# A change to a kernel

A Trainium2 kernel in raw Bass. Each change is traced through the code before it is run; then its result is given, and at the end why.

## The inputs

From the reference program:

~~~python
D_MODEL = 1024
BATCH = 1
SEQ = 512
DEPTH = 2
DEC_BATCH = 8
DEC_SEQ = 4
PAST_LEN = 4096
PAGE_SIZE = 128
POOL_WIDTH = 256
POOL_WINDOWS = (2, 4, 8, 16)
POOL_GROUPS = 4
POOL_GROUP_DIM = POOL_WIDTH // POOL_GROUPS
POOL_HIST = max(POOL_WINDOWS) - 1
CONV_WIDTH = 256
CONV_K = 31
CONV_HIST = CONV_K - 1
N_HEADS = 8
QK_NOPE = 64
QK_ROPE = 32
V_HEAD = 64
Q_LORA = 192
KV_LORA = 128
ROPE_BASE = 10000.0
Q_BLOCK = 128
SCONV_WIDTH = 256
SCONV_K = 3
SCONV_HIST = SCONV_K - 1
N_BRANCH = 4
IN_COLS = POOL_WIDTH + 2 * CONV_WIDTH + Q_LORA + KV_LORA + QK_ROPE + 3 * SCONV_WIDTH + N_BRANCH * D_MODEL
N_GROUPS = 4
EXPERTS_PER_GROUP = 4
N_EXPERTS = N_GROUPS * EXPERTS_PER_GROUP
TOP_K = 2
D_FF_EXPERT = 256
ALPHA = (2 * DEPTH) ** 0.25
BETA = (8 * DEPTH) ** -0.25
LN_EPS = 1e-5
RMS_EPS = 1e-6
kernel_name = 'hybrid_pool_conv_mla_shortconv_hmoe_step'
~~~

The reference program's inputs, by name, type and shape:

~~~text
x_prompt: float32 [1, 512, 1024]
x_sample: float32 [8, 4, 1024]
cache_ckv: float32 [2, 320, 128, 128]
cache_krope: float32 [2, 320, 128, 32]
state_pool: float32 [2, 8, 15, 256]
state_conv: float32 [2, 8, 30, 256]
state_sconv: float32 [2, 8, 2, 256]
page_table: int32 [8, 32]
ln1_g: float32 [2, 1024]
ln1_b: float32 [2, 1024]
ln2_g: float32 [2, 1024]
ln2_b: float32 [2, 1024]
w_in: float32 [2, 1024, 5984]
pool_w: float32 [2, 4, 64, 64]
pool_scale: float32 [2, 256]
conv_w: float32 [2, 31, 256]
conv_b: float32 [2, 256]
conv_ln_g: float32 [2, 256]
conv_ln_b: float32 [2, 256]
q_norm_g: float32 [2, 192]
kv_norm_g: float32 [2, 128]
w_uq: float32 [2, 192, 768]
w_uk: float32 [2, 128, 8, 64]
w_uv: float32 [2, 128, 8, 64]
sconv_w: float32 [2, 3, 256]
p_pool: float32 [2, 256, 1024]
p_conv: float32 [2, 256, 1024]
p_attn: float32 [2, 512, 1024]
p_sconv: float32 [2, 256, 1024]
w_o: float32 [2, 1024, 1024]
router_g: float32 [2, 1024, 4]
router_g_b: float32 [2, 4]
router_e: float32 [2, 1024, 16]
router_e_b: float32 [2, 16]
exp_w_gate: float32 [2, 16, 1024, 256]
exp_w_up: float32 [2, 16, 1024, 256]
exp_w_down: float32 [2, 16, 256, 1024]
~~~

## The kernel

This version passes the check below. Parts that the changes do not touch are left out, as marked.

~~~python
from contextlib import ExitStack
import concourse.bass as bass
from concourse import mybir
ALU = mybir.AluOpType
ACT = mybir.ActivationFunctionType
AX = mybir.AxisListType
F32 = mybir.dt.float32
I32 = mybir.dt.int32
P = 128
D = 1024
KD = D // P
SEQ = 512
DB = 8
DS = 4
HP = SEQ // 2
HS = DB * DS // 2
HN = HP + HS
N = 2 * HN
DEPTH = 2
# ... lines 20 to 26 left out
NB = 4
NG, EPG, NE, FF = 4, 4, 16, 256
ALPHA = (2 * DEPTH) ** 0.25
# ... lines 30 to 48 left out
        self.engine, self.sem, self.n = engine, sem, 0
    def step(self, ins):
        ins.then_inc(self.sem, 1)
        self.n += 1
    def settle(self, behind=0):
        if self.n > behind:
            self.engine.wait_ge(self.sem, self.n - behind)
# ... lines 56 to 64 left out
POS_BRANCH = 8
# ... lines 66 to 69 left out
def rows(t, l, tiles):
    return t[bass.ds(l, 1)].rearrange("a (k p) n -> p (a k) n", k=tiles)
def dealt(t, tiles):
    return t.rearrange("a (p k) n -> p (a k) n", k=tiles)
TOKENS = [(i * P, min(P, N - i * P)) for i in range(5)]
ROWS_OF = ((0, 0, HP), (HN, HP, HP))
def load_start(k):
    nc = k.nc
    @nc_block(nc)
    def _(block):
# ... lines 80 to 103 left out
        def _(pool):
# ... lines 105 to 124 stand in the diff
            for u in range(8):
# ... lines 126 to 172 left out
def project(k, l):
    nc, d, ps = k.nc, k.d, k.ps
    @nc_block(nc)
    def _(block):
        @block.sync
        def _(sp):
            one = bass.ds(l, 1)
# ... lines 180 to 189 left out
            for e in range(2):
                dst = k.wuv.rearrange("p (i e) n -> p e i n", e=2)[:, e, :, e * VH:(e + 1) * VH]
                src = d["w_uv"][one].rearrange("a p (i e) n -> (a p) e i n", e=2)[:, e]
                sp.dma_start(dst, src).then_inc(k.s_prm2, 16)
# ... lines 194 to 201 stand in the diff
            sp.dma_start(d["new_conv_sample"][one, :, 0:CONVH - DS], d["state_conv"][one, :, DS:CONVH]).then_inc(k.s_kept, 16)
# ... lines 203 to 205 left out
        def _(act):
            one = bass.ds(l, 1)
            act.dma_start(k.hpool[0:120, :], d["state_pool"][one].rearrange("a b t c -> (a b t) c")).then_inc(k.s_hist, 16)
            for g in range(2):
                act.dma_start(k.hconv[0:120, g, :],
                              d["state_conv"][one, 4 * g:4 * g + 4].rearrange("a b t c -> (a b t) c")).then_inc(k.s_hist, 16)
            act.dma_start(k.hsc[0:16, :], d["state_sconv"][one].rearrange("a b t c -> (a b t) c")).then_inc(k.s_hist, 16)
# ... lines 213 to 219 stand in the diff
            for c in range(2):
                act.dma_start(k.cw[:, c, :], d["conv_w"][one, :, c * P:(c + 1) * P].rearrange("a k p -> p (a k)")).then_inc(k.s_prm, 16)
                act.dma_start(k.sw[:, c, :], d["sconv_w"][one, :, c * P:(c + 1) * P].rearrange("a k p -> p (a k)")).then_inc(k.s_prm, 16)
# ... lines 223 to 304 left out
        def _(dve):
# ... lines 306 to 309 left out
            for c in range(2):
                for src, sums, view, t in ((k.up_p[:, c], k.wp, prompt, POOLH + SEQ), (k.up_s[:, c], k.ws, sample, POOLH + DS)):
                    last, step, i = src, 1, 0
                    for _ in range((2, 4)[c]):
# ... lines 314 to 318 left out
                        keep = {(0, 0): 0, (0, 1): 64, (1, 2): 0, (1, 3): 64}.get((c, i))
# ... lines 320 to 334 left out
            for c in range(2):
                ch.step(v.tensor_tensor(k.glu_p[:, c, CONVH:].rearrange("p (h n) -> p h n", h=2), prompt(k.ga[:, c]), prompt(k.gb[:, c]), ALU.mult))
# ... lines 337 to 343 stand in the diff
            for tap in range(CONVK):
# ... lines 345 to 373 left out
    return sum(name.endswith(engine) for name in B_UNITS[:upto])
def attend_inputs(k, l):
    nc, d, ps = k.nc, k.d, k.ps
    def bank(name):
        return ps[:, 2 * (B_AT[name] % 4):2 * (B_AT[name] % 4) + 2, :]
    def both(name, m=P):
        return bank(name)[0:m, :, 0:HN]
    @nc_block(nc)
    def _(block):
        @block.sync
        def _(sp):
            one = bass.ds(l, 1)
# ... lines 386 to 412 left out
            def take(name):
                act.wait_ge(k.b_mm, B_AT[name] + 1)
# ... lines 415 to 452 left out
            def take(name):
                dve.wait_ge(k.b_mm, B_AT[name] + 1)
# ... lines 455 to 580 left out
        at = bass.IndirectOffsetOnAxis(ap=k.idx[:, row:row + 1], axis=0)
# ... lines 582 to 584 left out
    nc, ps = k.nc, k.ps
# ... lines 586 to 666 left out
    nc, ps = k.nc, k.ps
    KR, S, PT, V, MISC = 2, 3, 5, 6, 7
# ... lines 669 to 769 left out
            def keep(u):
                for b in (0, 2):
                    act.wait_ge(k.d_kt, 4 * u + b + 1)
                    if u >= 2:
                        act.wait_ge(k.d_s, u - 1)
                    s.copy(k.kT[:, u % 2, b, :], ps[:, 0, :]).then_inc(k.d_kcA, 1)
# ... lines 776 to 808 left out
            def keep(u):
                dve.wait_ge(k.d_krt, u + 1)
                if u >= 2:
                    dve.wait_ge(k.d_s, u - 1)
                v.tensor_copy(k.krT[:, u % 2].rearrange("p b n -> p (b n)"), ps[:, KR, :]).then_inc(k.d_krc, 1)
                for b in (1, 3):
                    dve.wait_ge(k.d_kt, 4 * u + b + 1)
                    v.tensor_copy(k.kT[:, u % 2, b, :], ps[:, 1, :]).then_inc(k.d_kcD, 1)
# ... lines 817 to 858 left out
def merge(k, l):
    nc, d, ps = k.nc, k.d, k.ps
# ... lines 861 to 864 left out
    def _(block):
# ... lines 866 to 926 left out
        def _(dve):
            v = nc.vector
            for n, (mp, b, mi) in enumerate(units):
# ... lines 930 to 935 left out
                else:
# ... lines 937 to 944 stand in the diff
    for half in range(2):
# ... lines 946 to 961 stand in the diff
def norm_apply(act, nc, k, s, i, r):
    x = k.x1[0:r, i, :]
    act.wait_ge(s.rs, i + 1)
    nc.scalar.activation(x, x, ACT.Identity, scale=k.rn[0:r, i, 0:1], bias=k.rn[0:r, i, 1:2]).then_inc(s.z, 1)
def experts(k, l, n1, n2):
    nc, d, ps = k.nc, k.d, k.ps
    flat = k.xT.rearrange("p f h n -> p f (h n)")
    merged = k.merged.rearrange("p f h n -> p f (h n)")
    M, U = TILES, NE
# ... lines 971 to 982 stand in the diff
        def _(sp):
            one = bass.ds(l, 1)
            for n, name in enumerate(("ln1_g", "ln1_b")):
# ... lines 986 to 992 stand in the diff
                sp.dma_start(gu[:, 1].rearrange("p (k n) -> p k n", k=KD), dealt(d["exp_w_up"][one, e], KD)).then_inc(k.w_gu[e % 3], 16)
            def down(e):
                _, dn = weights(e)
                sp.dma_start(dn.rearrange("p (j n) -> p j n", j=2), dealt(d["exp_w_down"][one, e], 2)).then_inc(k.w_dn[e % 3], 16)
# ... lines 997 to 999 left out
# ... lines 1000 to 1010 stand in the diff
                down(e)
            sp.wait_ge(k.y_out[0], 16 * (M // 2))
            sp.wait_ge(k.y_out[1], 16 * (M // 2))
            for i, (c, r) in enumerate(TOKENS):
                for n in range(2):
# ... lines 1016 to 1031 stand in the diff
            def scatter(t):
                at = bass.IndirectOffsetOnAxis(ap=k.ids[:, t, 1:2], axis=0)
                pool.indirect_dma_start(k.y_rows, at, k.out[:, t % 2, :], None, bounds_check=2 * N - 1, oob_is_err=False).then_inc(k.y_out[t % 2], 16)
            def chosen_weights(t):
                gu, dn = weights(t)
# ... lines 1037 to 1047 stand in the diff
                    gather(t + 2)
# ... lines 1049 to 1051 left out
                if t >= 1:
# ... lines 1053 to 1058 stand in the diff
            def mix(i):
# ... lines 1060 to 1062 left out
                for f in range(KD):
                    w = slot(k, POS_WO + f // 2, 2, D)
                    for half in range(2):
                        t = m.matmul(ps[0:r, 2 * (i % 2) + half, :], merged[:, f, c:c + r], w[:, f % 2, 512 * half:512 * half + 512],
                                     start=(f == 0), stop=(f == KD - 1))
# ... lines 1068 to 1084 stand in the diff
            for i in range(5):
# ... lines 1086 to 1107 stand in the diff
                if t < U:
                    pe.wait_ge(k.w_gu[t % 3], 32 * (t // 3 + 1))
                else:
                    pe.wait_ge(k.o_in[t % 3][0], 16 * len(range(U + (t - U) % 3, t + 1, 3)))
# ... lines 1112 to 1117 stand in the diff
                    i = m.matmul(ps[:, 6 + t % 2, :], k.xgT[:, t % 2, f, :], gu[:, f], start=(f == 0), stop=(f == KD - 1))
# ... lines 1119 to 1142 left out
            for t in range(M):
# ... lines 1144 to 1147 left out
                    down(t - 1)
# ... lines 1149 to 1155 stand in the diff
                    t = m.transpose(ps[:, 4 + 2 * (i % 2) + f // 4, (f % 4) * P:(f % 4) * P + r], k.x1[0:r, i, f * P:(f + 1) * P], k.ident[0:r, 0:r])
                t.then_inc(n2.t, 1)
# ... lines 1158 to 1195 stand in the diff
                    act.wait_ge(k.m_gu, t - 1)
                s.copy(k.xgT[:, t % 2].rearrange("p (b f) n -> p b (f n)", b=2), ps[:, 4:6, :]).then_inc(k.m_xtc, 1)
# ... lines 1198 to 1203 left out
            for t in range(M):
# ... lines 1205 to 1207 left out
                if t >= 2:
                    act.wait_ge(k.m_h, t - 1)
                s.activation(k.sgf[:, t % 2, :], ps[:, 6 + t % 2, 0:FF], ACT.Silu).then_inc(k.m_sg, 1)
# ... lines 1211 to 1226 stand in the diff
                dve.wait_ge(k.m_wo, i + 1)
                x = k.x1[0:r, i, :]
                v.scalar_tensor_tensor(x.rearrange("p (b n) -> p b n", b=2), x.rearrange("p (b n) -> p b n", b=2), ALPHA,
# ... lines 1230 to 1247 stand in the diff
            step(v.tensor_tensor(k.g1[:], gl, spread(k.gm, T5), ALU.is_equal))
# ... lines 1249 to 1263 stand in the diff
                step(v.tensor_tensor(hot[:], k.es[:], spread(best, T5), ALU.is_equal))
                step(v.tensor_tensor(hot[:], hot[:], k.rank[:, None, :].broadcast_to(T5), ALU.mult))
# ... lines 1266 to 1282 stand in the diff
            dve.wait_ge(k.m_ra, 2)
            step(v.tensor_scalar(b1, k.e2[:], 1.0, None, ALU.add))
# ... lines 1285 to 1320 stand in the diff
                    dve.wait_ge(k.m_ht, t - 1)
# ... lines 1322 to 1328 stand in the diff
                    dve.wait_ge(k.m_dn, t - 1)
                v.tensor_copy(k.hT[:, t % 2].rearrange("p j n -> p (j n)"), ps[:, 2, 0:2 * P]).then_inc(k.m_htc, 1)
# ... lines 1331 to 1335 left out
            for t in range(M):
                hidden(t)
                if t >= 1:
# ... lines 1339 to 1354 stand in the diff
            pool.wait_ge(s, 16 * len(range(i // 4, STEPS, BUFS)))
    first = k.pool_sems[0].num
    pool.dma_reset(range(first, first + len(k.pool_sems)))
    pool.sem_clear(range(first, first + len(k.pool_sems)))
def end_layer(k):
# ... lines 1360 to 1372 left out
    first = k.c_in[0].num
# ... lines 1374 to 1381 stand in the diff
    @nc_block(nc)
# ... lines 1383 to 1393 left out
def build(nc, dram):
# ... lines 1395 to 1397 left out
    with ExitStack() as ctx:
        ctx.enter_context(nc.allow_non_contiguous_dma(reason="small parameters, features onto partitions"))
        def sb(name, shape, dt=F32):
            return ctx.enter_context(nc.sbuf_tensor(name, shape, dt))
        k.ps = ctx.enter_context(nc.psum_tensor("ps", [P, 8, 512], F32))
        k.xT = sb("xT", [P, KD, 2, HN])
# ... lines 1404 to 1408 left out
        k.ident, k.ones, k.rot = sb("ident", [P, P]), sb("ones", [P, P]), sb("rot", [P, P])
# ... lines 1410 to 1415 left out
        k.eps, k.prm, k.cw, k.sw = sb("eps", [P, 2]), sb("prm", [P, 44]), sb("cw", [P, 2, CONVK]), sb("sw", [P, 2, SCK])
        k.wuqn, k.wuqr = sb("wuqn", [P, 2, 512]), sb("wuqr", [P, 2, 256])
        k.wuk, k.wuv, k.poolw = sb("wuk", [P, 512]), sb("wuv", [P, NH, P]), sb("poolw", [P, 2, P])
        k.router, k.rbias = sb("router", [P, KD, NG + NE]), sb("rbias", [P, NG + NE])
        k.tail, k.stail = sb("tail", [CONVH, 3, 256]), sb("stail", [HS, 3, 2, 256])
        k.stat = sb("stat", [P, 2])
        at = 0
        def take(*shape):
            nonlocal at
            size = 1
            for x in shape:
                size *= x
            assert at + size <= ARENA, (at, shape)
            t = arena[:, at:at + size]
            at += size
            if len(shape) == 1:
                return t
            names = "abcd"[:len(shape)]
            return t.rearrange(f"p ({' '.join(names)}) -> p {' '.join(names)}", **dict(zip(names, shape)))
        k.xin, k.xins = take(4, D), take(2, D)
        at = 0
# ... lines 1437 to 1441 left out
        at = shared
        k.lat = take(NH, 2, HN)
        queries = at
        k.sqq, k.sqk, k.sqc = take(2, 2, HN), take(2, HN), take(2, 2, HN)
        k.rq, k.rk, k.rc = take(2, HN), take(2, HN), take(2, HN)
        at = queries
# ... lines 1448 to 1451 left out
        at = shared
# ... lines 1453 to 1456 left out
        k.ga, k.gb, k.cg, k.hh, k.cv = (take(2, 2, HN) for _ in range(5))
        k.kcat = take(3, 2, 2, HS)
        assert at <= work
        at = work + 4 * 2 * HN
        k.hpool, k.hconv, k.hsc = take(256), take(2, 256), take(256)
        at = work
        k.prob, k.probT = take(3, 512), take(2, 512)
        k.mx, k.nm, k.sm, k.rs = (take(32) for _ in range(4))
        at = work
# ... lines 1466 to 1468 left out
        at = queries
# ... lines 1470 to 1472 left out
        at = queries
# ... lines 1474 to 1498 stand in the diff
        k.down_table = d["exp_w_down"].rearrange("l e (p j) n -> (l e p) (j n)", j=2)
# ... lines 1500 to 1504 left out
        k.layer_sems = []
        def layer(name):
            k.layer_sems.append(sem(name))
            return k.layer_sems[-1]
        k.s_const, k.s_set, k.s_xt, k.s_xc, k.s_idx, k.s_rows, k.z_out = sem("s_const"), sem("s_set"), sem("s_xt"), sem("s_xc"), sem("s_idx"), sem("s_rows"), sem("z_out")
        k.s_x = [sem(f"s_x{i}") for i in range(5)]
        k.w_free = layer("w_free")
        k.s_hist, k.s_prm, k.s_prm2, k.s_out, k.s_kept = layer("s_hist"), layer("s_prm"), layer("s_prm2"), layer("s_out"), layer("s_kept")
# ... lines 1513 to 1521 left out
        k.d_pn, k.d_pnt, k.d_pnc, k.d_pvn, k.d_fin = layer("d_pn"), layer("d_pnt"), layer("d_pnc"), layer("d_pvn"), layer("d_fin")
# ... lines 1523 to 1529 stand in the diff
        k.m_xt, k.m_xtc, k.m_gu, k.m_sg, k.m_h = layer("m_xt"), layer("m_xtc"), layer("m_gu"), layer("m_sg"), layer("m_h")
# ... lines 1531 to 1534 left out
# ... lines 1535 to 1549 stand in the diff
# ... lines 1550 to 1568 left out
def constants():
# ... lines 1570 to 1573 left out
    pos = np.concatenate([half, np.concatenate([HP + np.arange(HP), past + np.arange(HS) % DS])])
# ... lines 1575 to 1617 left out
~~~

## The check

Each version is built for the chip and then run in the instruction-level simulator with its race detector on. The run must end, and the outputs must be finite and agree with the reference within bounds. A version can fail by a data race, a semaphore race, a deadlock, NaN or inf, wrong values, a read of memory that it has not written, or a refusal by the build. The simulator fills memory that was never written with NaN and refuses most reads of bytes that still belong to an earlier tile.

## Change 1, to the kernel above

~~~diff
--- before.py
+++ after.py
@@ -105,20 +105,21 @@
             for i, (t, v) in enumerate(((k.ones, 1.0), (k.eps[:, 0:1], LN_EPS), (k.eps[:, 1:2], RMS_EPS),
                                         (k.wuv, 0.0), (k.poolw, 0.0))):
                 pool.memset(t if i in (1, 2) else t[:], v).then_inc(k.s_set, 1)
-            pool.memset(k.lost[:], LOST).then_inc(k.s_set, 1)
             pool.memset(k.valid[:, 0:4], 1.0).then_inc(k.s_set, 1)
             pool.memset(k.valid[:, 4:5], 0.0).then_inc(k.s_set, 1)
-            pool.wait_ge(k.s_set, 8)
+            pool.memset(k.bits[:, 0:1], 7).then_inc(k.s_set, 1)
+            pool.memset(k.bits[:, 1:2], P - 1).then_inc(k.s_set, 1)
+            pool.wait_ge(k.s_set, 9)
             pool.memset(k.valid[0:32, 4:5], 1.0).then_inc(k.s_set, 1)
             pool.memset(k.seen[:, 0, :], 0.0).then_inc(k.s_set, 1)
             pool.memset(k.run[:], 0.0).then_inc(k.s_set, 1)
-            for t, pattern, base, step in ((k.iota_e[:], [[1, NE]], 0, 0), (k.iota_u[:], [[1, MORE]], 0, 0),
-                                           (k.down_e[:], [[-1, NE]], NE - 1, 0), (k.wrow[:], [[0, 1]], 0, 1),
-                                           (k.meta[:, :, :, 0], [[0, 2], [P, 5]], 0, 1),
-                                           (k.meta[:, :, :, 1], [[N, 2], [P, 5]], 0, 1),
-                                           (k.meta[:, :, :, 3], [[0, 2], [0, 5]], 0, 0)):
+            for t, pattern, base, step in ((k.first_e[:], [[P, NE]], 0, 0), (k.iota_u[:], [[1, MORE]], 0, 0),
+                                           (k.more_e[:], [[-P, NE]], (NE - 1) * P, 0), (k.wrow[:], [[0, 1]], 0, 1),
+                                           (k.iota_p[:], [[1, P]], 0, 0), (k.iota_t[:], [[1, TILES]], 0, 0),
+                                           (k.meta[:, :, :, 0], [[0, 2], [P, 5]], -LOST, 1),
+                                           (k.meta[:, :, :, 1], [[N, 2], [P, 5]], -LOST, 1)):
                 pool.iota(t, pattern, base=base, channel_multiplier=step, allow_small_or_imprecise_dtypes=True).then_inc(k.s_set, 1)
-            pool.wait_ge(k.s_set, 18)
+            pool.wait_ge(k.s_set, 20)
         @block.tensor
         def _(pe):
             pe.wait_ge(k.s_const, 16 * 11)
@@ -194,8 +195,8 @@
             for g in range(NG):
                 o = 64 * (g % 2)
                 sp.dma_start(k.poolw[o:o + 64, g // 2, o:o + 64], d["pool_w"][one, g].rearrange("a p n -> (a p) n")).then_inc(k.s_prm2, 16)
-            sp.dma_start(k.router[:, :, 0:NG], dealt(d["router_g"][one], KD)).then_inc(k.s_prm2, 16)
-            sp.dma_start(k.router[:, :, NG:NG + NE], dealt(d["router_e"][one], KD)).then_inc(k.s_prm2, 16)
+            sp.dma_start(k.router[:, :, 0:NG], rows(d["router_g"], l, KD)).then_inc(k.s_prm2, 16)
+            sp.dma_start(k.router[:, :, NG:NG + NE], rows(d["router_e"], l, KD)).then_inc(k.s_prm2, 16)
             sp.dma_start(k.rbias[:, 0:NG], d["router_g_b"][one].broadcast_to([P, NG])).then_inc(k.s_prm2, 16)
             sp.dma_start(k.rbias[:, NG:NG + NE], d["router_e_b"][one].broadcast_to([P, NE])).then_inc(k.s_prm2, 16)
             sp.dma_start(d["new_pool_sample"][one, :, 0:POOLH - DS], d["state_pool"][one, :, DS:POOLH]).then_inc(k.s_kept, 16)
@@ -213,7 +214,8 @@
             for n, (dst, name, pat) in enumerate((
                     (k.prm[:, 32:34], "pool_scale", "a (c p) -> p (a c)"), (k.prm[:, 34:36], "conv_b", "a (c p) -> p (a c)"),
                     (k.prm[:, 36:38], "conv_ln_g", "a (c p) -> p (a c)"), (k.prm[:, 38:40], "conv_ln_b", "a (c p) -> p (a c)"),
-                    (k.prm[:, 42:43], "kv_norm_g", "a (c p) -> p (a c)"))):
+                    (k.prm[:, 42:43], "kv_norm_g", "a (c p) -> p (a c)"), (k.prm[:, 0:KD], "ln2_g", "a (c p) -> p (a c)"),
+                    (k.prm[:, KD:2 * KD], "ln2_b", "a (c p) -> p (a c)"))):
                 act.dma_start(dst, d[name][one].rearrange(pat, p=P)).then_inc(k.s_prm, 16)
             act.dma_start(k.prm[:, 40:41], d["q_norm_g"][one, 0:P].rearrange("a p -> p a")).then_inc(k.s_prm, 16)
             act.dma_start(k.prm[0:QL - P, 41:42], d["q_norm_g"][one, P:QL].rearrange("a p -> p a")).then_inc(k.s_prm, 16)
@@ -337,7 +339,7 @@
                 ch.step(v.tensor_tensor(k.glu_s[:, c].rearrange("p (h b) t -> p h b t", h=2)[:, :, :, CONVH:], sample(k.ga[:, c]), sample(k.gb[:, c]), ALU.mult))
                 ch.step(v.tensor_tensor(k.kcat[:, 1, c], k.ga[:, c, :, HP:HN], k.gb[:, c, :, HP:HN], ALU.mult))
             ch.settle()
-            dve.wait_ge(k.s_prm, 16 * 11)
+            dve.wait_ge(k.s_prm, 16 * 13)
             def windows(src_p, src_s, c, tap):
                 return (src_p[:, c, tap:tap + SEQ].rearrange("p (h n) -> p h n", h=2),
                         src_s[:, c].rearrange("p (h b) t -> p h b t", h=2)[:, :, :, tap:tap + DS])
@@ -937,8 +939,10 @@
                     v.tensor_tensor(g, g, p, ALU.mult).then_inc(k.e_t, 1)
                     dve.wait_ge(k.e_t, n - 2 * mp - 1)
                     v.tensor_tensor(out, out, g, ALU.add).then_inc(k.e_mg, 1)
-TILES, MORE = 24, 8
-LOST = 1e6
+CAP = P
+MORE = 8
+TILES = NE * CAP // P + MORE
+LOST = 4096
 PLACE = ((2, 4), (5, 7), (0, 8))
 def norm_stats(dve, v, k, ch, s, i, r):
     x = k.x1[0:r, i, :]
@@ -946,16 +950,11 @@
         ch.step(v.bn_stats(k.bn[0:r, i % 2, half, :], x[:, 512 * half:512 * half + 512]))
     ch.settle()
     v.bn_aggr(k.mv[0:r, i, :], k.bn[0:r, i % 2].rearrange("p h n -> p (h n)")).then_inc(s.mv, 1)
+def norm_shift(dve, v, k, ch, s, i, r):
     dve.wait_ge(s.sd, i + 1)
     ch.step(v.reciprocal(k.rn[0:r, i, 0:1], k.rn[0:r, i, 0:1]))
     ch.settle()
     v.scalar_tensor_tensor(k.rn[0:r, i, 1:2], k.mv[0:r, i, 0:1], -1.0, k.rn[0:r, i, 0:1], ALU.mult, ALU.mult).then_inc(s.rs, 1)
-def norm_scale(dve, v, k, ch, s, i, r, gb):
-    x = k.x1[0:r, i, :]
-    dve.wait_ge(s.z, i + 1)
-    ch.step(v.tensor_tensor(x, x, gb[0:r, 0, :], ALU.mult))
-    ch.settle()
-    v.tensor_tensor(x, x, gb[0:r, 1, :], ALU.add).then_inc(s.x, 1)
 def norm_root(act, nc, k, s, i, r):
     act.wait_ge(s.mv, i + 1)
     nc.scalar.activation(k.rn[0:r, i, 0:1], k.mv[0:r, i, 1:2], ACT.Sqrt, bias=k.eps[0:r, 0:1]).then_inc(s.sd, 1)
@@ -971,12 +970,6 @@
     def weights(t):
         a, b = PLACE[t % 3]
         return k.bank9[:, a:a + 2, :], k.bank9[:, b, :]
-    def turned(act, i):
-        c, r = TOKENS[i]
-        act.wait_ge(n2.t, i + 1)
-        b = 4 + 2 * (i % 2)
-        nc.scalar.copy(flat[:, :, c:c + r].rearrange("p (b f) n -> p b f n", b=2),
-                       ps[:, b:b + 2, :].rearrange("p b (f n) -> p b f n", f=4)[:, :, :, 0:r]).then_inc(n2.c, 1)
     @nc_block(nc)
     def _(block):
         @block.sync
@@ -986,7 +979,6 @@
                 sp.dma_start(k.lnp[:, n, :], d[name][one].broadcast_to([P, D])).then_inc(k.m_ln, 16)
             for i, (c, r) in enumerate(TOKENS):
                 sp.dma_start(k.x1[0:r, i, :], k.x_rows[c:c + r]).then_inc(k.m_res, 16)
-            sp.dma_start(k.table.rearrange("(p t) w -> p (t w)", p=P), k.lost[:]).then_inc(k.m_tab, 16)
             def gate_up(e):
                 gu, _ = weights(e)
                 sp.dma_start(gu[:, 0].rearrange("p (k n) -> p k n", k=KD), dealt(d["exp_w_gate"][one, e], KD)).then_inc(k.w_gu[e % 3], 16)
@@ -1000,11 +992,9 @@
             sp.wait_ge(k.m_wo, 5)
             gate_up(1)
             gate_up(2)
-            sp.wait_ge(n1.st[0], 16 * 3)
-            sp.wait_ge(n1.st[1], 16 * 2)
-            sp.wait_ge(n1.t, 5)
+            sp.wait_ge(n1.x, 5)
             for n, name in enumerate(("ln2_g", "ln2_b")):
-                sp.dma_start(k.xp[:, n, :], d[name][one].broadcast_to([P, D])).then_inc(k.m_ln2, 16)
+                sp.dma_start(k.lnp[:, n, :], d[name][one].broadcast_to([P, D])).then_inc(k.m_ln2, 16)
             for e in range(3, U):
                 sp.wait_ge(k.m_dn, e - 2)
                 gate_up(e)
@@ -1016,16 +1006,13 @@
                     sp.dma_start(k.pairs[0:r, i, n, :], k.y_rows[n * N + c:n * N + c + r]).then_inc(k.m_rows[i], 16)
             for i, (c, r) in enumerate(TOKENS):
                 sp.wait_ge(n2.x, i + 1)
-                sp.dma_start(k.x_rows[c:c + r], k.x1[0:r, i, :]).then_inc(n2.st[0], 16)
-            sp.wait_ge(n2.st[0], 16 * 5)
+                sp.dma_start(k.x_rows[c:c + r], k.x1[0:r, i, :]).then_inc(n2.st, 16)
+            sp.wait_ge(n2.st, 16 * 5)
         @block.gpsimd
         def _(pool):
-            pool.wait_ge(k.m_tab, 16)
-            pool.wait_ge(k.m_slot, 1)
-            for n in range(2):
-                for i, (c, r) in enumerate(TOKENS):
-                    at = bass.IndirectOffsetOnAxis(ap=k.sloti[0:r, n, i:i + 1], axis=0)
-                    pool.indirect_dma_start(k.table, at, k.meta[0:r, n, i, :], None).then_inc(k.m_meta[5 * n + i], 16)
+            for i, (c, r) in enumerate(TOKENS):
+                pool.wait_ge(n1.x, i + 1)
+                pool.dma_start(k.x1_rows[c:c + r], k.x1[0:r, i, :]).then_inc(n1.st, 16)
             def gather(t):
                 at = bass.IndirectOffsetOnAxis(ap=k.ids[:, t, 0:1], axis=0)
                 pool.indirect_dma_start(k.xg[:, t % 2, :], None, k.x1_rows, at, bounds_check=N - 1, oob_is_err=False).then_inc(k.g_in[t % 2], 16)
@@ -1037,11 +1024,11 @@
                 at = bass.IndirectOffsetOnAxis(ap=k.wids[:, t - U:t - U + 1], axis=0)
                 for w, (dst, table) in enumerate(((gu[:, 0], k.gate_table), (gu[:, 1], k.up_table), (dn, k.down_table))):
                     pool.indirect_dma_start(dst, None, table, at).then_inc(k.o_in[t % 3][w], 16)
-            pool.wait_ge(n1.st[0], 16 * 3)
-            pool.wait_ge(n1.st[1], 16 * 2)
+            pool.wait_ge(n1.st, 16 * 5)
             pool.wait_ge(k.m_ids, 1)
             gather(0)
             gather(1)
+            pool.wait_ge(k.m_wid, 1)
             for t in range(M + 1):
                 if t + 2 < M:
                     pool.wait_ge(k.m_xt, t + 1)
@@ -1053,6 +1040,13 @@
                     pool.wait_ge(k.m_yA, t)
                     pool.wait_ge(k.m_yD, t)
                     scatter(t - 1)
+            pool.wait_ge(k.m_ln2, 16 * 2)
+            for i, (c, r) in enumerate(TOKENS):
+                x = k.x1[0:r, i, :]
+                pool.wait_ge(n2.t, i + 1)
+                nc.gpsimd.tensor_tensor(x, x, k.lnp[0:r, 0, :], ALU.mult).then_inc(n2.p, 1)
+                pool.wait_ge(n2.p, i + 1)
+                nc.gpsimd.tensor_tensor(x, x, k.lnp[0:r, 1, :], ALU.add).then_inc(n2.x, 1)
         @block.tensor
         def _(pe):
             m = nc.tensor
@@ -1068,17 +1062,17 @@
                 t.then_inc(k.m_wo, 1)
             def turn1(i):
                 c, r = TOKENS[i]
-                pe.wait_ge(n1.xp, i + 1)
+                pe.wait_ge(n1.x, i + 1)
                 if i >= 1:
                     pe.wait_ge(n1.c, i)
                 for f in range(KD):
-                    t = m.transpose(ps[:, 4 + f // 4, (f % 4) * P:(f % 4) * P + r], k.xp[0:r, i % 2, f * P:(f + 1) * P], k.ident[0:r, 0:r])
+                    t = m.transpose(ps[:, 4 + f // 4, (f % 4) * P:(f % 4) * P + r], k.x1[0:r, i, f * P:(f + 1) * P], k.ident[0:r, 0:r])
                 t.then_inc(n1.t, 1)
             def logits(i):
                 c, r = TOKENS[i]
                 pe.wait_ge(n1.c, i + 1)
                 for f in range(KD):
-                    t = m.matmul(ps[0:r, 6, i * 20:(i + 1) * 20], k.x1T[:, f, 0:r], k.router[:, f, :], start=(f == 0), stop=(f == KD - 1))
+                    t = m.matmul(ps[0:r, 6, i * 20:(i + 1) * 20], k.x1T[:, i % 2, f, 0:r], k.router[:, f, :], start=(f == 0), stop=(f == KD - 1))
                 t.then_inc(k.m_lg, 1)
             for i in range(4):
                 slot_ready(k, pe, POS_WO + i)
@@ -1086,22 +1080,32 @@
                 mix(i)
                 if i >= 2:
                     turn1(i - 2)
-                    logits(i - 2)
-            for i in (3, 4):
-                turn1(i)
-                logits(i)
+                if i >= 3:
+                    logits(i - 3)
+            turn1(3)
+            logits(2)
+            logits(3)
+            turn1(4)
+            logits(4)
             pe.wait_ge(k.m_hot, 1)
             both = k.both.rearrange("p i e -> p (i e)")
             seen = k.seen.rearrange("p i e -> p (i e)")
             m.matmul(ps[:, 7, 0:5 * NE], k.before[:], both, start=True, stop=False)
             m.matmul(ps[:, 7, 0:5 * NE], k.ones[:], seen[:, 0:5 * NE], start=False, stop=True)
             m.matmul(ps[:, 7, 5 * NE:6 * NE], k.ones[:], seen[:, 5 * NE:6 * NE], start=True, stop=True).then_inc(k.m_pos, 1)
+            for n in range(2):
+                pe.wait_ge(k.m_slot, n + 1)
+                for i, (c, r) in enumerate(TOKENS):
+                    t = m.matmul(ps[:, 6, 128:128 + 3 * M], k.here[0:r, n, i, :], k.sent[0:r, n, i].rearrange("p c t -> p (c t)"),
+                                 start=(n == 0 and i == 0), stop=(n == 1 and i == 4))
+            t.then_inc(k.m_back, 1)
             def turn(t):
                 pe.wait_ge(k.g_in[t % 2], 16 * (t // 2 + 1))
                 if t >= 1:
                     pe.wait_ge(k.m_xtc, t)
+                x = k.xg[:, t % 2, :].rearrange("t (p k) -> t k p", k=KD)
                 for f in range(KD):
-                    i = m.transpose(ps[:, 4 + f // 4, (f % 4) * P:(f % 4 + 1) * P], k.xg[:, t % 2, f * P:(f + 1) * P], k.ident[:])
+                    i = m.transpose(ps[:, 4 + f // 4, (f % 4) * P:(f % 4 + 1) * P], x[:, f, :], k.ident[:])
                 i.then_inc(k.m_xt, 1)
             def gate_up(t):
                 pe.wait_ge(k.m_xtc, t + 1)
@@ -1112,6 +1116,8 @@
                     pe.wait_ge(k.o_in[t % 3][1], 16 * len(range(U + (t - U) % 3, t + 1, 3)))
                 if t >= 2:
                     pe.wait_ge(k.m_h, t - 1)
+                if t == 0:
+                    pe.wait_ge(k.m_wid, 1)
                 gu, _ = weights(t)
                 gu = gu.rearrange("p w (k n) -> p k w n", k=KD)
                 for f in range(KD):
@@ -1149,7 +1155,7 @@
                 turn_h(t)
             down(M - 1)
             for i, (c, r) in enumerate(TOKENS):
-                pe.wait_ge(n2.x, i + 1)
+                pe.wait_ge(n2.z, i + 1)
                 if i >= 2:
                     pe.wait_ge(n2.c, i - 1)
                 for f in range(KD):
@@ -1158,38 +1164,24 @@
         @block.scalar
         def _(act):
             s = nc.scalar
-            def deal(i):
-                c, r = TOKENS[i]
-                act.wait_ge(n1.x, i + 1)
-                if i >= 2:
-                    act.wait_ge(n1.t, i - 1)
-                    act.wait_ge(n1.st[i % 2], 16 * (i // 2))
-                s.copy(k.xp[0:r, i % 2, :].rearrange("t (k p) -> t k p", k=KD), k.x1[0:r, i, :].rearrange("t (p k) -> t k p", k=KD)).then_inc(n1.xp, 1)
-                act.wait_ge(n1.xp, i + 1)
-                act.dma_start(k.x1_rows[c:c + r], k.xp[0:r, i % 2, :]).then_inc(n1.st[i % 2], 16)
             def keep(i):
                 c, r = TOKENS[i]
                 act.wait_ge(n1.t, i + 1)
-                if i >= 1:
-                    act.wait_ge(k.m_lg, i)
-                s.copy(k.x1T[:, :, 0:r].rearrange("p (b f) n -> p b f n", b=2), ps[:, 4:6, :].rearrange("p b (f n) -> p b f n", f=4)[:, :, :, 0:r]).then_inc(n1.c, 1)
+                if i >= 2:
+                    act.wait_ge(k.m_lg, i - 1)
+                s.copy(k.x1T[:, i % 2, :, 0:r].rearrange("p (b f) n -> p b f n", b=2),
+                       ps[:, 4:6, :].rearrange("p b (f n) -> p b f n", f=4)[:, :, :, 0:r]).then_inc(n1.c, 1)
             for i in range(5):
+                if i >= 2:
+                    keep(i - 2)
                 norm_root(act, nc, k, n1, i, TOKENS[i][1])
                 norm_apply(act, nc, k, n1, i, TOKENS[i][1])
-                if i >= 1:
-                    deal(i - 1)
-                if i >= 2:
-                    keep(i - 2)
-            deal(4)
             keep(3)
             keep(4)
             act.wait_ge(k.m_r, 1)
             s.activation(k.ge[:], k.ge[:], ACT.Exp).then_inc(k.m_ra, 1)
             act.wait_ge(k.m_r, 2)
             s.activation(k.e2[:], k.e2[:], ACT.Exp).then_inc(k.m_ra, 1)
-            for x in k.m_meta:
-                act.wait_ge(x, 16)
-            act.dma_start(k.back.rearrange("p t w -> p (t w)"), k.table.rearrange("(p t) w -> p (t w)", p=P)).then_inc(k.m_back, 16)
             def keep_rows(t):
                 act.wait_ge(k.m_xt, t + 1)
                 if t >= 2:
@@ -1211,16 +1203,30 @@
                 if t >= 1:
                     keep_out(t - 1)
             keep_out(M - 1)
+            def turned(i):
+                c, r = TOKENS[i]
+                act.wait_ge(n2.t, i + 1)
+                for f in range(KD):
+                    t = s.activation(flat[:, f, c:c + r], ps[:, 4 + 2 * (i % 2) + f // 4, (f % 4) * P:(f % 4) * P + r], ACT.Identity,
+                                     scale=k.prm[:, f:f + 1], bias=k.prm[:, KD + f:KD + f + 1])
+                t.then_inc(n2.c, 1)
             for i in range(5):
                 norm_root(act, nc, k, n2, i, TOKENS[i][1])
-                norm_apply(act, nc, k, n2, i, TOKENS[i][1])
                 if i >= 1:
-                    turned(act, i - 1)
-            turned(act, 4)
+                    norm_apply(act, nc, k, n2, i - 1, TOKENS[i - 1][1])
+                if i >= 2:
+                    turned(i - 2)
+            norm_apply(act, nc, k, n2, 4, TOKENS[4][1])
+            turned(3)
+            turned(4)
         @block.vector
         def _(dve):
             v = nc.vector
             ch = Chain(dve, k.m_chain)
+            def step(ins):
+                ch.step(ins)
+                ch.settle()
+            step(v.memset(k.lg[:], 0.0))
             dve.wait_ge(k.m_ln, 16 * 2)
             dve.wait_ge(k.m_res, 16 * 5)
             for i, (c, r) in enumerate(TOKENS):
@@ -1230,18 +1236,18 @@
                                        ps[0:r, 2 * (i % 2):2 * (i % 2) + 2, :], ALU.mult, ALU.add).then_inc(n1.r, 1)
                 dve.wait_ge(n1.r, i + 1)
                 norm_stats(dve, v, k, ch, n1, i, r)
-                norm_scale(dve, v, k, ch, n1, i, r, k.lnp)
-            def step(ins):
-                ch.step(ins)
-                ch.settle()
+                norm_shift(dve, v, k, ch, n1, i, r)
+                dve.wait_ge(n1.z, i + 1)
+                step(v.tensor_tensor(x, x, k.lnp[0:r, 0, :], ALU.mult))
+                v.tensor_tensor(x, x, k.lnp[0:r, 1, :], ALU.add).then_inc(n1.x, 1)
             def spread(t, shape):
                 return t[:, :, None].broadcast_to(shape)
             T5, T80 = [P, 5, 4], [P, 5, NE]
-            step(v.memset(k.lg[:], 0.0))
+            dve.wait_ge(k.m_lg, 4)
+            ch.step(v.tensor_tensor(k.lg[:, 0:4], ps[:, 6, 0:80].rearrange("p (i c) -> p i c", c=20),
+                                    k.rbias[:, None, :].broadcast_to([P, 4, 20]), ALU.add))
             dve.wait_ge(k.m_lg, 5)
-            step(v.tensor_copy(k.lg[:, 0:4], ps[:, 6, 0:80].rearrange("p (i c) -> p i c", c=20)))
-            step(v.tensor_copy(k.lg[0:32, 4], ps[0:32, 6, 80:100]))
-            step(v.tensor_tensor(k.lg[:], k.lg[:], k.rbias[:, None, :].broadcast_to([P, 5, 20]), ALU.add))
+            step(v.tensor_tensor(k.lg[0:32, 4], ps[0:32, 6, 80:100], k.rbias[0:32], ALU.add))
             gl = k.lg[:, :, 0:NG]
             step(v.tensor_reduce(k.gm[:], gl, AX.X, ALU.max))
             v.tensor_tensor(k.ge[:], gl, spread(k.gm, T5), ALU.subtract).then_inc(k.m_r, 1)
@@ -1249,15 +1255,9 @@
             step(v.tensor_tensor(k.g1[:], k.g1[:], k.rank[:, None, :].broadcast_to(T5), ALU.mult))
             step(v.tensor_reduce(k.r1[:], k.g1[:], AX.X, ALU.max))
             step(v.tensor_tensor(k.g1[:], k.g1[:], spread(k.r1, T5), ALU.is_equal))
-            el = k.lg[:, :, NG:NG + NE]
-            for g in range(NG):
-                x = el[:, :, 4 * g:4 * g + 4]
-                oh = k.g1[:, :, g:g + 1].broadcast_to(T5)
-                if g == 0:
-                    step(v.tensor_tensor(k.es[:], x, oh, ALU.mult))
-                else:
-                    step(v.tensor_tensor(k.tt[:], x, oh, ALU.mult))
-                    step(v.tensor_tensor(k.es[:], k.es[:], k.tt[:], ALU.add))
+            el = k.lg[:, :, NG:NG + NE].rearrange("p i (g j) -> p i g j", g=NG)
+            step(v.tensor_tensor(k.far.rearrange("p i (g j) -> p i g j", g=NG), el, k.g1[:, :, :, None].broadcast_to([P, 5, NG, EPG]), ALU.mult))
+            ch.step(v.tensor_reduce(k.es[:], k.far.rearrange("p i (g j) -> p i j g", g=NG), AX.X, ALU.add))
             step(v.tensor_tensor(k.g1[:], k.g1[:], spread(k.valid, T5), ALU.mult))
             def first(best, hot, n):
                 step(v.tensor_reduce(best, k.es[:], AX.X, ALU.max))
@@ -1266,17 +1266,18 @@
                 step(v.tensor_reduce(k.r1[:], hot[:], AX.X, ALU.max))
                 step(v.tensor_tensor(hot[:], hot[:], spread(k.r1, T5), ALU.is_equal))
                 out = k.hot[:, n].rearrange("p i (g j) -> p i g j", g=NG)
-                step(v.tensor_tensor(out, k.g1[:, :, :, None].broadcast_to([P, 5, NG, EPG]),
-                                     hot[:, :, None, :].broadcast_to([P, 5, NG, EPG]), ALU.mult))
+                ch.step(v.tensor_tensor(out, k.g1[:, :, :, None].broadcast_to([P, 5, NG, EPG]),
+                                        hot[:, :, None, :].broadcast_to([P, 5, NG, EPG]), ALU.mult))
             b1, b2 = k.b12[:, 0, :], k.b12[:, 1, :]
             first(b1, k.o1, 0)
             step(v.scalar_tensor_tensor(k.es[:], k.o1[:], NEG, k.es[:], ALU.mult, ALU.add))
             first(b2, k.o2, 1)
             v.tensor_tensor(k.e2[:], b2, b1, ALU.subtract).then_inc(k.m_r, 1)
+            ch.settle()
             step(v.tensor_tensor(k.both[:], k.hot[:, 0], k.hot[:, 1], ALU.add))
-            for i in range(5):
+            for i in range(4):
                 step(v.tensor_tensor(k.seen[:, i + 1, :], k.seen[:, i, :], k.both[:, i, :], ALU.add))
-            v.tensor_copy(k.stat[:, 0:1], k.eps[:, 0:1]).then_inc(k.m_hot, 1)
+            v.tensor_tensor(k.seen[:, 5, :], k.seen[:, 4, :], k.both[:, 4, :], ALU.add).then_inc(k.m_hot, 1)
             dve.wait_ge(k.m_ra, 1)
             step(v.tensor_reduce(k.gw[:], k.ge[:], AX.X, ALU.add))
             step(v.reciprocal(k.gw[:], k.gw[:]))
@@ -1285,36 +1286,43 @@
             step(v.reciprocal(b1, b1))
             step(v.tensor_tensor(b1, b1, k.gw[:], ALU.mult))
             step(v.tensor_tensor(b2, b1, k.e2[:], ALU.mult))
-            step(v.tensor_copy(k.meta[:, :, :, 2], k.b12[:]))
+            ch.step(v.tensor_copy(k.meta[:, :, :, 2], k.b12[:]))
             dve.wait_ge(k.m_pos, 1)
             pos = ps[:, 7, 0:5 * NE].rearrange("p (i e) -> p i e", e=NE)
             count = ps[:, 7, 5 * NE:6 * NE]
             a, b = k.run[:, 0], k.run[:, 1]
-            step(v.tensor_scalar(k.far[:], pos, float(P), None, ALU.is_ge))
-            step(v.tensor_scalar(k.off[:], count, float(P), None, ALU.is_gt))
-            step(v.scalar_tensor_tensor(k.more[:], pos, 2.0 * P, k.far[:], ALU.is_ge, ALU.add))
-            for n in (3, 4):
-                step(v.scalar_tensor_tensor(k.more[:], pos, float(n * P), k.more[:], ALU.is_ge, ALU.add))
-            for n in (2, 3, 4):
-                out = a[:, 8:8 + NE] if n == 4 else k.off[:]
-                step(v.scalar_tensor_tensor(out, count, float(n * P), k.off[:], ALU.is_gt, ALU.add))
+            step(v.tensor_scalar(k.off[:], count, float(CAP), None, ALU.is_gt))
+            for n in (1, 2, 3):
+                out = a[:, 8:8 + NE] if n == 3 else k.off[:]
+                step(v.scalar_tensor_tensor(out, count, float(CAP + n * P), k.off[:], ALU.is_gt, ALU.add))
             for n, (x, y) in enumerate(((a, b), (b, a), (a, b), (b, a))):
                 step(v.tensor_tensor(y[:, 8:8 + NE], x[:, 8:8 + NE], x[:, 8 - (1 << n):8 - (1 << n) + NE], ALU.add))
-            step(v.tensor_tensor(k.off[:], a[:, 7:7 + NE], k.down_e[:], ALU.add))
-            step(v.tensor_tensor(k.far[:], k.far[:], k.off[:, None, :].broadcast_to(T80), ALU.mult))
-            step(v.scalar_tensor_tensor(k.addr[:], pos, float(TILES), k.far[:], ALU.mult, ALU.add))
-            step(v.scalar_tensor_tensor(k.addr[:], k.more[:], 1.0 - P * TILES, k.addr[:], ALU.mult, ALU.add))
-            step(v.tensor_tensor(k.addr[:], k.addr[:], k.iota_e[:, None, :].broadcast_to(T80), ALU.add))
+            step(v.scalar_tensor_tensor(k.off[:], a[:, 7:7 + NE], float(P), k.more_e[:], ALU.mult, ALU.add))
+            step(v.scalar_tensor_tensor(k.far[:], pos, float(CAP), k.off[:, None, :].broadcast_to(T80), ALU.is_ge, ALU.mult))
+            step(v.tensor_tensor(k.addr[:], pos, k.far[:], ALU.add))
+            step(v.tensor_tensor(k.addr[:], k.addr[:], k.first_e[:, None, :].broadcast_to(T80), ALU.add))
+            flat_hot = k.hot.rearrange("p n i e -> p n (i e)")
+            step(v.tensor_tensor(flat_hot, flat_hot, k.addr.rearrange("p i e -> p (i e)")[:, None, :].broadcast_to([P, 2, 5 * NE]), ALU.mult))
+            step(v.tensor_reduce(k.slotf[:], k.hot[:], AX.X, ALU.add))
+            step(v.tensor_copy(k.sloti[:], k.slotf[:]))
+            ch.step(v.tensor_tensor(k.tile_i[:], k.sloti[:], k.bits[:, None, 0:1].broadcast_to([P, 2, 5]), ALU.logical_shift_right))
+            step(v.tensor_tensor(k.sloti[:], k.sloti[:], k.bits[:, None, 1:2].broadcast_to([P, 2, 5]), ALU.bitwise_and))
+            tile = k.tile_i.rearrange("p n i -> p (n i)")
+            step(v.tensor_tensor(k.into[:], k.iota_t[:, None, :].broadcast_to([P, 10, TILES]), tile[:, :, None].broadcast_to([P, 10, TILES]), ALU.is_equal))
+            ch.step(v.tensor_tensor(k.sent.rearrange("p n i c t -> p (n i) c t"), k.into[:, :, None, :].broadcast_to([P, 10, 3, TILES]),
+                                    k.meta.rearrange("p n i c -> p (n i) c")[:, :, :, None].broadcast_to([P, 10, 3, TILES]), ALU.mult))
             for n in range(2):
-                step(v.tensor_tensor(k.hot[:, n], k.hot[:, n], k.addr[:], ALU.mult))
-            step(v.tensor_reduce(k.slotf[:], k.hot[:], AX.X, ALU.add))
-            v.tensor_copy(k.sloti[:], k.slotf[:]).then_inc(k.m_slot, 1)
+                ch.settle()
+                v.tensor_tensor(k.here[:, n], k.iota_p[:, None, :].broadcast_to([P, 5, P]),
+                                k.sloti[:, n, :, None].broadcast_to([P, 5, P]), ALU.is_equal).then_inc(k.m_slot, 1)
             step(v.tensor_tensor(k.cmp[:], k.iota_u[:, :, None].broadcast_to([P, MORE, NE]), a[:, None, 8:8 + NE].broadcast_to([P, MORE, NE]), ALU.is_ge))
             step(v.tensor_reduce(k.which[:], k.cmp[:], AX.X, ALU.add))
+            dve.wait_ge(k.m_back, 1)
+            back = ps[:, 6, 128:128 + 3 * M].rearrange("p (c t) -> p c t", c=3)
+            v.tensor_scalar(k.ids.rearrange("p t c -> p c t"), back[:, 0:2, :], float(LOST), None, ALU.add).then_inc(k.m_ids, 1)
+            step(v.tensor_copy(k.wt[:], back[:, 2, :]))
             step(v.tensor_scalar(k.which[:], k.which[:], float(NE - 1), float(P), ALU.min, ALU.mult))
-            step(v.tensor_scalar(k.wids[:], k.which[:], k.wrow[:, 0:1], None, ALU.add))
-            dve.wait_ge(k.m_back, 16)
-            v.tensor_copy(k.ids[:], k.back[:, :, 0:2]).then_inc(k.m_ids, 1)
+            v.tensor_scalar(k.wids[:], k.which[:], k.wrow[:, 0:1], None, ALU.add).then_inc(k.m_wid, 1)
             def hidden(t):
                 dve.wait_ge(k.m_sg, t + 1)
                 if t >= 2:
@@ -1322,7 +1330,7 @@
                 h = k.h[:, t % 2].rearrange("p (j f) -> p f j", j=2)
                 g = k.sgf[:, t % 2].rearrange("p (f j) -> p f j", j=2)
                 u = ps[:, 6 + t % 2, FF:2 * FF].rearrange("p (f j) -> p f j", j=2)
-                v.scalar_tensor_tensor(h, g, k.back[:, t, 2:3], u, ALU.mult, ALU.mult).then_inc(k.m_h, 1)
+                v.scalar_tensor_tensor(h, g, k.wt[:, t:t + 1], u, ALU.mult, ALU.mult).then_inc(k.m_h, 1)
             def keep_hidden(t):
                 dve.wait_ge(k.m_ht, t + 1)
                 if t >= 2:
@@ -1339,16 +1347,15 @@
                     keep_out(t - 1)
                 keep_hidden(t)
             keep_out(M - 1)
-            dve.wait_ge(k.m_ln2, 16 * 2)
             for i, (c, r) in enumerate(TOKENS):
                 dve.wait_ge(k.m_rows[i], 32)
                 x = k.x1[0:r, i, :]
-                ch.step(v.scalar_tensor_tensor(x, x, ALPHA, k.pairs[0:r, i, 0, :], ALU.mult, ALU.add))
-                ch.settle()
-                ch.step(v.tensor_tensor(x, x, k.pairs[0:r, i, 1, :], ALU.add))
-                ch.settle()
+                step(v.scalar_tensor_tensor(x, x, ALPHA, k.pairs[0:r, i, 0, :], ALU.mult, ALU.add))
+                step(v.tensor_tensor(x, x, k.pairs[0:r, i, 1, :], ALU.add))
                 norm_stats(dve, v, k, ch, n2, i, r)
-                norm_scale(dve, v, k, ch, n2, i, r, k.xp)
+                if i >= 1:
+                    norm_shift(dve, v, k, ch, n2, i - 1, TOKENS[i - 1][1])
+            norm_shift(dve, v, k, ch, n2, 4, TOKENS[4][1])
 def forget_caches(k, pool):
     for i in range(BUFS * 4):
         for s in (k.c_in[i], k.c_inr[i]):
@@ -1374,8 +1381,7 @@
     caches = range(first, first + len(k.c_in + k.c_inr))
     nc.gpsimd.dma_reset(caches)
     nc.gpsimd.sem_clear(caches)
-    for s in k.layer_sems:
-        nc.sync.sem_clear(s)
+    nc.gpsimd.sem_clear(range(k.layer_sems[0].num, k.layer_sems[0].num + len(k.layer_sems)))
     nc.all_engine_barrier()
 def store_end(k):
     nc, d = k.nc, k.d
@@ -1474,25 +1480,29 @@
         k.cc, k.merged, k.sg = take(4, 2, HN), take(KD, 2, HN), take(2, 2, HN)
         k.bank9 = space[:, 0:9 * SLOT].rearrange("p (s n) -> p s n", s=9)
         at = 9 * SLOT - STREAM
-        k.x1, k.xp, k.x1T = take(5, D), take(2, D), take(KD, P)
-        at += 32
-        k.xg, k.xgT, k.h, k.hT, k.out = take(2, D), take(2, KD, P), take(2, FF), take(2, 2, P), take(2, D)
+        k.x1, k.xg = take(5, D), take(2, D)
+        k.lg = take(5, 20)
+        k.g1, k.ge, k.es, k.o1, k.o2 = (take(5, 4) for _ in range(5))
+        k.gm, k.r1, k.gw, k.e2 = (take(5) for _ in range(4))
+        k.b12, k.slotf, k.hot, k.which, k.off = take(2, 5), take(2, 5), take(2, 5, NE), take(MORE), take(NE)
+        k.both, k.addr, k.far = (take(5, NE) for _ in range(3))
+        k.wt, k.bn, k.mv, k.rn = take(TILES), take(2, 2, 6), take(5, 2), take(5, 2)
+        assert at <= queries + 4 * 2 * HN
+        at = queries + 4 * 2 * HN
+        k.xgT, k.h, k.hT, k.out = take(2, KD, P), take(2, FF), take(2, 2, P), take(2, D)
         k.sgf, k.lnp = take(2, FF), take(2, D)
+        k.cmp, k.here, k.into, k.sent = take(MORE, NE), take(2, 5, P), take(10, TILES), take(2, 5, 3, TILES)
+        k.x1T = k.xT.rearrange("p f h n -> p (f h n)")[:, 0:2 * D].rearrange("p (s k n) -> p s k n", s=2, k=KD)
         k.pairs = space[:, 0:10 * D].rearrange("p (i c n) -> p i c n", i=5, c=2)
-        k.lg = take(5, 20)
-        k.g1, k.ge, k.es, k.tt, k.o1, k.o2 = (take(5, 4) for _ in range(6))
-        k.gm, k.r1, k.gw, k.e2 = (take(5) for _ in range(4))
-        k.b12, k.slotf, k.hot, k.cmp, k.which, k.off = take(2, 5), take(2, 5), take(2, 5, NE), take(MORE, NE), take(MORE), take(NE)
-        k.both, k.addr, k.far, k.more = (take(5, NE) for _ in range(4))
-        k.back, k.bn, k.mv, k.rn = take(TILES, 4), take(2, 2, 6), take(5, 2), take(5, 2)
         k.seen, k.run = sb("seen", [P, 6, NE]), sb("run", [P, 2, 8 + NE])
         k.valid, k.before = sb("valid", [P, 5]), sb("before", [P, P])
-        k.iota_e, k.iota_u, k.down_e, k.wrow = sb("iota_e", [P, NE]), sb("iota_u", [P, MORE]), sb("down_e", [P, NE]), sb("wrow", [P, 1])
-        k.sloti, k.wids, k.ids = sb("sloti", [P, 2, 5], I32), sb("wids", [P, MORE], I32), sb("ids", [P, TILES, 2], I32)
-        k.meta, k.lost = sb("meta", [P, 2, 5, 4]), sb("lost", [P, TILES * 4])
+        k.first_e, k.iota_u, k.more_e, k.wrow = sb("first_e", [P, NE]), sb("iota_u", [P, MORE]), sb("more_e", [P, NE]), sb("wrow", [P, 1])
+        k.iota_p, k.iota_t, k.bits = sb("iota_p", [P, P]), sb("iota_t", [P, TILES]), sb("bits", [P, 2], I32)
+        k.sloti, k.tile_i = sb("sloti", [P, 2, 5], I32), sb("tile_i", [P, 2, 5], I32)
+        k.wids, k.ids = sb("wids", [P, MORE], I32), sb("ids", [P, TILES, 2], I32)
+        k.meta = sb("meta", [P, 2, 5, 3])
         k.x_rows = nc.dram_tensor("x_rows", [N, D], F32, kind="Internal").ap()
         k.x1_rows = nc.dram_tensor("x1_rows", [N, D], F32, kind="Internal").ap()
-        k.table = nc.dram_tensor("slot_table", [P * TILES, 4], F32, kind="Internal").ap()
         k.y_rows = nc.dram_tensor("y_rows", [2 * N, D], F32, kind="Internal").ap()
         k.gate_table = d["exp_w_gate"].rearrange("l e (p k) n -> (l e p) (k n)", k=KD)
         k.up_table = d["exp_w_up"].rearrange("l e (p k) n -> (l e p) (k n)", k=KD)
@@ -1523,7 +1533,7 @@
         k.d_ft, k.d_lat, k.d_chain = layer("d_ft"), layer("d_lat"), layer("d_chain")
         k.e_cm, k.e_c, k.e_g, k.e_sg, k.e_p = layer("e_cm"), layer("e_c"), layer("e_g"), layer("e_sg"), layer("e_p")
         k.e_mg, k.e_t = layer("e_mg"), layer("e_t")
-        k.m_ln, k.m_res, k.m_tab, k.m_wo = layer("m_ln"), layer("m_res"), layer("m_tab"), layer("m_wo")
+        k.m_ln, k.m_res, k.m_wo, k.m_wid = layer("m_ln"), layer("m_res"), layer("m_wo"), layer("m_wid")
         k.m_lg, k.m_r, k.m_ra, k.m_chain, k.m_hot = layer("m_lg"), layer("m_r"), layer("m_ra"), layer("m_chain"), layer("m_hot")
         k.m_pos, k.m_slot, k.m_back, k.m_ids, k.m_ln2 = layer("m_pos"), layer("m_slot"), layer("m_back"), layer("m_ids"), layer("m_ln2")
         k.m_rows = [layer(f"m_rows{i}") for i in range(5)]
@@ -1535,15 +1545,15 @@
         k.c_inr = [sem(f"c_inr{i}") for i in range(BUFS * 4)]
         k.pool_sems = k.c_in + k.c_inr
         assert [s.num for s in k.pool_sems] == list(range(k.c_in[0].num, k.c_in[0].num + len(k.pool_sems)))
-        k.m_meta, k.g_in, k.y_out = k.pool_sems[0:10], k.pool_sems[10:12], k.pool_sems[12:14]
-        k.o_in = [k.pool_sems[14 + 3 * i:17 + 3 * i] for i in range(3)]
+        k.g_in, k.y_out = k.pool_sems[0:2], k.pool_sems[2:4]
+        k.o_in = [k.pool_sems[4 + 3 * i:7 + 3 * i] for i in range(3)]
         k.layer_sems += k.w_in
         k.prompt_sems = [k.c_s, k.c_t, k.c_v, k.c_m, k.c_exp, k.c_pn, k.c_pt, k.c_lat, k.c_chain]
         n1, n2 = Tiles(), Tiles()
         n1.mv, n1.sd, n1.rs, n1.z, n1.x = (layer(f"n1_{name}") for name in ("mv", "sd", "rs", "z", "x"))
-        n1.t, n1.c, n1.st, n1.r, n1.xp = layer("n1_t"), layer("n1_c"), [layer("n1_st0"), layer("n1_st1")], layer("n1_r"), layer("n1_xp")
+        n1.t, n1.c, n1.r, n1.st = layer("n1_t"), layer("n1_c"), layer("n1_r"), k.pool_sems[13]
         n2.mv, n2.sd, n2.rs, n2.z, n2.x, n2.t, n2.c = k.prompt_sems[0:7]
-        n2.st = [k.prompt_sems[7]]
+        n2.st, n2.p = k.prompt_sems[7], k.prompt_sems[8]
         norms = (n1, n2)
         load_start(k)
         with nc.Fori(0, DEPTH) as l:
~~~

### Trace

1. Hunks in order.
   - load_start: drops the `k.lost` fill and adds `k.bits`, `first_e`, `more_e`, `iota_p`, `iota_t`. Meta columns 0 and 1 are biased by -LOST. The `s_set` waits become 9 and 20.
   - project: the router loads use `rows`. ln2 gain and bias go into `prm[:, 0:16]`. The `s_prm` wait goes from 11 to 13.
   - Constants: CAP=128, TILES=16+8=24, LOST=4096. `norm_stats` is split and `norm_scale` goes.
   - experts, sync and pool: the slot table goes, x1 rows are stored by pool, ln2 goes into `lnp`, and pool does the final affine.
   - experts, PE: turn1 reads `x1`, logits lag one tile, and a matmul sorts slots into bank 6. `turn` reads strided columns.
   - experts, ACT: `deal` goes, `x1T` has two halves, and `turned` applies gain and bias.
   - experts, DVE: two router reads of bank 6, new slot arithmetic, `wt`, `m_wid`.
   - end_layer: one range clear by pool replaces a clear per member of `layer_sems`.
   - build: arena layout, new SBUF tensors, semaphore assignments.

2. Setup counts. The first five memsets give 5, the two `valid` memsets 7, the two `bits` memsets 9, so the wait for 9 fits. Three more memsets give 12, and eight iotas give 20. That equals `pool.wait_ge(k.s_set, 20)`.

3. ACT parameters. The tuple list grows from 5 to 7 entries, so 11 becomes 13, as the DVE wait says. `"a (c p) -> p (a c)"` puts feature 128c+p at column c, and the transpose of block f puts feature 128f+p on partition p. `scale=k.prm[:, f:f + 1]` matches. The router in `rows` order matches turn1's blocks. Expert gate and up weights stay dealt as 8p+k, and `turn` picks `"t (p k) -> t k p"`, so they match as well.

4. Slot arithmetic. With pos<128 the slot is 128e+pos. Otherwise it is pos + 128·prefix + 128(15-e) + 128e = 128(16+prefix) + (pos-128). The counts compare against 128, 256, 384 and 512, which covers up to 544 tokens. Extra tiles number at most 1088/128, so 8. Shift by 7 and mask by 127 use int32 `bits`. An empty slot sums to 0, plus 4096, beyond N-1=543 and 2N-1=1087, so its gather and scatter are dropped. A filled slot returns its index. This closes.

5. Do the ACT and PE loops of the first norm deadlock? PE runs mix 0 and 1; mix 2, turn1(0); mix 3, turn1(1), logits(0); mix 4, turn1(2), logits(1); then turn1(3), logits(2), logits(3), turn1(4), logits(4). keep(2) needs `m_lg`>=1, supplied by logits(0). keep(3) needs 2, from logits(1), and keep(4) needs 3, from logits(2). turn1(4) needs `n1.c`>=4, from keep(3). No cycle shows in the printed waits; the opening lines of `mix` are left out.

6. Arena aliasing. The second group starts at `queries + 4*2*HN`, which is where `merged` starts, with 8·544=4352 elements. `xgT`, `h`, `hT` and `out` fill 5120 elements and `sgf` fills to 5632, so the early-loaded `lnp` starts beyond both `merged` and `sg` (ends at 5440). `xgT` is first written after `m_xt`, which follows all mixes on PE. `x1T` takes 2048 of the 4352 elements of `xT`; `turned` writes there only after the logits. The ln2 load over `lnp` waits for `n1.x`>=5, incremented by the last reader. Closed.

7. Bank 6 during the router. The DVE has `dve.wait_ge(k.m_lg, 4)` and then reads `ps[:, 6, 0:80]`, on all four quadrants. PE, after logits(3), runs turn1(4) and then logits(4), which writes `ps[0:r, 6, 80:100]` for r=32: bank 6, quadrant 0. Does anything hold logits(4) until that read ends? logits(4) waits for `n1.c`>=5, from keep(4), which waits for `n1.t`>=5 and `m_lg`>=3. turn1(4) waits for `n1.x`>=5, which the DVE raises before the read is issued. No wait names the completion of the read. The old code waited for 5 before its first read. The Trainium skill's PSUM page says a TensorE write and a VectorE read of one bank and quadrant collide even at disjoint columns. The accesses are unordered. Whether the detector reports them depends on its granularity.

8. Bank 6 afterwards. The sort matmuls write columns 128:200 after `m_slot`, later than the router reads. The DVE reads them after `m_back`. gate_up(0), also in bank 6, waits for `m_wid`, raised after `step(v.tensor_copy(k.wt[:], ...))` has settled; that wait also covers the `ids` read, since DVE order puts it earlier. Banks 4 and 5 are separate. Closed.

9. The final norm. ACT does root(i), apply(i-1), turned(i-2); DVE does stats(i), shift(i-1). root(1) needs stats(1), and apply(0) needs shift(0), so both advance. PE transposes after `n2.z`. Pool multiplies in place after `n2.t`, waits for `n2.p`>=i+1 between its two operations, and SP stores after `n2.x`. All operands are in SBUF, legal for GpSimd. Closed by `pool.wait_ge(n2.p, i + 1)`.

10. The clear at the layer's end. The new line clears numbers from `k.layer_sems[0].num` for `len(k.layer_sems)`. Are the members consecutive? `layer_sems[0]` is `w_free`. The names up to `m_rows` are made by `layer`. Then `k.c_inr = [sem(...) for i in range(BUFS * 4)]` takes numbers without joining the list. After that come eight more members: `n1_mv`, `sd`, `rs`, `z`, `x`, `t`, `c`, `r`. The assert on `pool_sems` shows that numbers rise with creation.

11. Can the `w_in` members rescue the range? If `w_in` is numbered above `w_free`, the span from `w_free` to `n1_r` holds every member plus at least the BUFS·4 of `c_inr`, so it is longer than the range and the tail, `n1_*`, stays uncleared. If `w_in` is numbered below `w_free`, the range starts above it and misses it. Under rising numbers some member is missed either way; the range also reaches numbers that are not members. The creation of `w_in` and the body of `sem` are left out, so this rests on rising numbers.

12. Consequence in layer 1. Suppose `n1.x` is still 5. turn1(0)'s `pe.wait_ge(n1.x, 1)` then passes at once, and PE reads `x1` while the DVE is still writing it. Likewise `norm_shift` passes on an old `n1.sd` while ACT writes `rn`. If `w_in` is missed instead, weight waits pass before the DMA lands. Each is an unordered access to the same memory.

13. Weighing. First met is the unordered pair on bank 6 in layer 0, between `ps[:, 6, 0:80]` read at `m_lg`>=4 and logits(4). Behind it stands the non-consecutive range clear, which would show as unordered accesses in layer 1. Both point to a data race; the doubt is the detector's bank granularity and the unseen numbering. The forecast is a failure by data race.

Verdict before the run: it fails with a data race (chance of passing: 25 in 100).

### Result

The version failed with a data race.

~~~text
PsumBankConflict: PSUM bank conflict (core 0): PE WRITE(ps) and the earlier DVE READ(ps) both use PSUM bank 6, partitions 0-31, and nothing orders them: the earlier instruction is DVE instruction #648 and engine PE is only synchronized with DVE instructions through #647.
Prior Instruction I-7815 : DVE TensorTensor wait:S[m_lg]>=4 out=[dt.float32@space_set+25600:[[37888, 128], [1, 80]]] in=[dt.float32@ps_set+3072:[[4096, 128], [1, 80]], dt.float32@rbias_set:[[20, 128], [0, 4], [1, 20]]] op=AluOpType.add  update:S[m_chain]++1
Current Instruction I-6552 :  PE Matmult wait:S[n1_c]>=5 out=[dt.float32@ps_set+3152:[[4096, 32], [1, 20]]] in=[dt.float32@router_set:[[160, 128], [1, 20]], dt.float32@xT_set:[[4352, 128], [1, 32]]] start_tensor_calc=True stop_tensor_calc=False tile_size=(128, 32) tile_position=(0, 0) 
~~~

## Trying a fix

Step 7 found this fault: the earlier DVE read, #648, waits for m_lg>=4, while PE's current write, gated by n1_c>=5, is logits(4) on bank 6, partitions 0-31. Waiting for 5 before both reads orders them. Steps 10 and 11's likely range fault is mended by clearing each consecutive run.

~~~diff
--- before.py
+++ after.py
@@ -1244,8 +1244,7 @@
                 return t[:, :, None].broadcast_to(shape)
             T5, T80 = [P, 5, 4], [P, 5, NE]
-            dve.wait_ge(k.m_lg, 4)
+            dve.wait_ge(k.m_lg, 5)
             ch.step(v.tensor_tensor(k.lg[:, 0:4], ps[:, 6, 0:80].rearrange("p (i c) -> p i c", c=20),
                                     k.rbias[:, None, :].broadcast_to([P, 4, 20]), ALU.add))
-            dve.wait_ge(k.m_lg, 5)
             step(v.tensor_tensor(k.lg[0:32, 4], ps[0:32, 6, 80:100], k.rbias[0:32], ALU.add))
             gl = k.lg[:, :, 0:NG]
@@ -1382,5 +1381,8 @@
     nc.gpsimd.dma_reset(caches)
     nc.gpsimd.sem_clear(caches)
-    nc.gpsimd.sem_clear(range(k.layer_sems[0].num, k.layer_sems[0].num + len(k.layer_sems)))
+    nums = sorted({s.num for s in k.layer_sems})
+    edges = [0] + [i for i in range(1, len(nums)) if nums[i] != nums[i - 1] + 1] + [len(nums)]
+    for i, j in zip(edges, edges[1:]):
+        nc.gpsimd.sem_clear(range(nums[i], nums[j - 1] + 1))
     nc.all_engine_barrier()
 def store_end(k):
~~~

Both router reads now follow the fifth `m_lg` increment, and PE's next writes to bank 6 wait for `m_slot`, so the conflict closes without a cycle: logits(4) needs nothing from those reads. The run-wise clear covers exactly the members of `layer_sems`, whatever their numbers. What remains is a fault that the first stop hid, in the slot sort, the final norm or the arena, where some lines are left out. Chance of passing: 77 in 100.

The patched version passed the check.

The run confirms the patched version as a whole; it was not run on a chip. Waiting for the fifth `m_lg` increment cures the bank fault. It gives up the early read of tiles 0 to 3 beside logits(4). Placing tile 4's logits in bank 7, whose first printed use waits for `m_hot`, might keep that overlap. The clear by runs was not tested alone: its need rests on left-out lines, so it is not proven.

## Why change 1 failed

The rule that decides is in the Trainium skill's PSUM page: a TensorE write and a VectorE read of one bank and quadrant must be ordered, whatever the columns. Before the change, `dve.wait_ge(k.m_lg, 5)` ahead of the first read protected these lines. On a chip an actual overlap raises `PSUM_COLLISION` and can give the read wrong data. Whether the two overlap in time there was not run.

The trace in hindsight. The forecast was right. Step 7 decided it, with the exact pair and the wait chain, and the result settles its doubt about granularity: the checker works by bank and partitions. Steps 10 to 12 rest on left-out lines (`sem`, the creation of `w_in`, the size of `BUFS`). The range clear they blame is likely a real second fault: `len(k.layer_sems)` is too short when non-members such as `c_inr` lie between the members. No run showed it: the first message comes from the bank pair, and the patched version changed both places at once.

To carry over. When a change lowers a semaphore threshold so that VectorE reads part of a PSUM bank early, check every later TensorE write to that bank and quadrant, disjoint columns included, for an order after that read, by a direct wait or through a chain of waits.
